# A change to a kernel

A Trainium2 kernel in raw Bass. Each change is traced through the code before it is run; then its result is given, and at the end why.

## The inputs

From the reference program:

~~~python
D_MODEL = 1024
BATCH = 1
SEQ = 512
DEPTH = 2
GRID_W = 64
CTX_LEN = 256
CHUNK = 128
A_GROUPS = 4
A_W = D_MODEL // 2
A_GROUP_DIM = A_W // A_GROUPS
B_HEAD_DIM = 64
B_W = D_MODEL // 2
B_HEADS = B_W // B_HEAD_DIM
WIN_H = 8
WIN_W = 16
MIX_IN = 2 * A_W + 3 * B_W
MIX_OUT = A_W + B_W
CONV_K = 31
CONV_W = D_MODEL
FFN = 4 * D_MODEL
N_EVEN = (DEPTH + 1) // 2
N_ODD = DEPTH // 2
EPS = 1e-6
NEG = -1e30
CHUNK_2 = 64
Q_BLOCK = 128
N_A_LAYERS = DEPTH // 2
N_B_LAYERS = DEPTH - N_A_LAYERS
HEAD_DIM = 64
FOX_HEADS = D_MODEL // HEAD_DIM
DIFF_HEADS = D_MODEL // (2 * HEAD_DIM)
DIFF_V_DIM = 2 * HEAD_DIM
D_FF = 2816
CONV_WIDTH = 3
ROPE_THETA = 10000.0
LN_EPS = 1e-5
RMS_EPS = 1e-5
DN_ALPHA = (2 * DEPTH) ** 0.25
DN_BETA = (8 * DEPTH) ** -0.25
_drawn_inputs = setup_inputs
def setup_inputs(seed=0):
    out = dict(first_inputs(seed))
    for name, value in second_inputs(seed + 1).items():
        if name != "x":
            out[name + "_2"] = value
    return out
def setup_inputs(seed=0):
    import zlib
    import numpy as np
    out = dict(_drawn_inputs(seed))
    spreads = {}
    factors = {'ctx': 83.264,
     'ln_v_g': 23.121,
     'b_sp': 10.768,
     'rpb': 64.0,
     'b_pw1': 8.0,
     'b_dw': 7.974,
     'ln_c_g': 5.343,
     'ln_c_b': 8.0,
     'b_pw2': 8.0,
     'b_lambda_2': 3.184,
     'b_subln_g_2': 83.556,
     'ffn_conv_b_2': 6.414,
     'c_ctx': 8.0}
    for name, (base, spread) in spreads.items():
        noise = np.random.default_rng([zlib.crc32(name.encode()), seed]).standard_normal(out[name].shape)
        drawn = base * np.exp(spread * noise) if base else spread * noise
        out[name] = __import__('jax').numpy.asarray(drawn.astype(out[name].dtype))
    for name, factor in factors.items():
        out[name] = (out[name] * factor).astype(out[name].dtype)
    return out
~~~

## The kernel

This version passes the check below. Parts that the changes do not touch are left out, as marked.

~~~python
import concourse.bass as bass
from concourse import mybir
from contextlib import ExitStack
F32 = mybir.dt.float32
F32R = mybir.dt.float32r
ALU = mybir.AluOpType
ACT = mybir.ActivationFunctionType
AX = mybir.AxisListType
ALPHA = (2 * 2) ** 0.25
NRAW = 4
NHL = 2
NEGV = -1e30
# ... lines 13 to 29 left out
        self.h, self.n, self.at = handle, 0, {}
    def inc(self, *key, by=1):
        self.n += by
        self.at[key] = self.n
        return self.h, by
    def also(self, *key):
        self.at[key] = self.n
    def of(self, *key):
        return self.h, self.at[key] if Signal.sure else self.at.get(key, 0)
    def past(self, *key):
        return self.h, self.at.get(key, 0)
    def now(self):
        return self.h, self.n
# ... lines 43 to 45 left out
    def wait_ge(self, h, v):
        if self.had.get(id(h), 0) < v:
            self.e.wait_ge(h, v)
            self.had[id(h)] = v
class Counting:
    def then_inc(self, h, by):
        return self
    def wait_ge(self, h, v):
        return self
    def matmul(self, *a, **k):
        return self
# ... lines 57 to 59 left out
def program(nc, I, out):
    ctx = ExitStack()
    with ctx:
        base = [(nc.sbuf_base + 31) // 32 * 32]
        def at(name, shape, dt, off):
            return nc.alloc_sbuf_tensor_at(name, shape, dt, offset=off)
        def grab(nbytes):
            o = base[0]
            base[0] += (nbytes + 31) // 32 * 32
            return o
        def sb(name, shape, dt=F32):
            n = 4
            for s in shape[1:]:
                n *= s
            return at(name, shape, dt, grab(n))
        RAW = [sb(f"RAW{i}", [128, 2048]) for i in range(NRAW)]
        WHI = [sb(f"WHI{i}", [128, 2048], F32R) for i in range(NHL)]
# ... lines 77 to 82 stand in the diff
        GHI = at("GHI", [128, 8, 512], F32R, gofs)
        GLO = at("GLO", [128, 8, 512], F32R, gofs + 16384)
# ... lines 85 to 90 stand in the diff
        KC = at("KC", [128, 4, 256], F32, gofs + 24576)
        VCX = at("VCX", [128, 2, 512], F32, gofs + 28672)
        YP = at("YP", [128, 8, 542], F32, gofs)
        QV = at("QV", [128, 4, 1024], F32, qofs)
        ACC = sb("ACC", [128, 2048])
        VEC = sb("VEC", [128, NVEC])
        IDT = sb("IDT", [128, 128])
        ONE = sb("ONE", [128, 128])
        SC = sb("SC", [128, 16])
        MOD = sb("MOD", [128, 96])
        MODC = sb("MODC", [128, 16])
        AB = sb("AB", [128, 64])
        SM = sb("SM", [128, 64])
        CM = sb("CM", [128, 128])
        NRM = sb("NRM", [128, 48])
        sofs = base[0]
        room = nc.sbuf_usable_end - sofs
        assert room >= 16 * 2048, room
        T = [at(f"T{i}", [128, 512], F32, sofs + 2048 * i)[:, :] for i in range(14)]
        S1, S2 = [at(f"S{i + 1}", [128, 512], F32, sofs + 2048 * (14 + i)) for i in range(2)]
        PS = [ctx.enter_context(nc.psum_tensor(f"PS{i}", [128, 512], F32)) for i in range(8)]
# ... lines 112 to 161 left out
        mix("aout", cols(I["a_w_out"], 0, 8, 0, 1024))
        GRP = [(0, 8), (8, 8), (16, 6)]
        def cffn_ws(l):
            ws = []
            for g0, n in GRP:
                ws += [(I["ffn_w_in"][l], 0, 8, [(m * 128, 128), (2816 + m * 128, 128)]) for m in range(g0, g0 + n)]
                ws += cols(I["ffn_w_out"][l], g0 * 128, n, 0, 1024)
            return ws
        mix("cffn0", cffn_ws(0))
        diff_w = []
        for p in range(5):
            if p < 4:
                diff_w += [(w, 0, 8, [(128 * p, 128), (512 + 128 * p, 128)]) for w in (I["kv_w"], I["b_w_q"])]
            if p:
                diff_w += cols(I["kv_w"], 0, 8, 768 + 256 * p, 1024 + 256 * p)
        mix("diff", diff_w)
        mix("bout", cols(I["b_w_out"], 0, 8, 0, 1024))
        mix("cffn1", cffn_ws(1))
        sigs = {}
        def signal(name):
# ... lines 182 to 187 stand in the diff
        l_sw = [signal(f"l_sw{s}") for s in range(2)]
        l_out = [signal(f"l_out{s}") for s in range(3)]
        gemm, stat, spread, mvec, msum, score, trans, pv, conv, row = [
# ... lines 191 to 198 stand in the diff
        GB = (0, 1, 2, 5, 6)
        where = {}
        at_t = lambda name, shape, off: at(name, shape, F32, sofs + off)
        MK, KT, VT, UT, GT, QT = CM, Q1[:, 0:4, :], Q1[:, 4:8, :], G1[:, 0:4, :], G1[:, 4:8, :], G2[:, 0:4, :]
        AOH, AOL = [at(n, [128, 4, 512], F32R, o) for n, o in (("AOH", gofs + 16384), ("AOL", qofs))]
        LNG, WSP, BSP = T[10], T[11], T[12]
        ST6 = at_t("ST6", [128, 256], 19456)
        LA = [[T[0], T[1]], [T[2], T[3]]]
        BH = at_t("BH", [128, 9, 256], 8192)
        PTA = [[T[13], S1[:, :]], [S2[:, :], at_t("PTA", [128, 512], 17408)[:, :]]]
        SA = SM[:, 24:60]
        TILES = ((0, 1), (1, 2), (2, 3), (3, 0))
        VF = [t[:, :] for t in T[0:4]]
# ... lines 212 to 282 left out
        USE = {}
# ... lines 284 to 293 left out
        def src_of(hi, lo, ready, order=range(8)):
# ... lines 295 to 298 left out
        def spec(mean, ecol, A, B, halves=True, keep=True, mods=None):
# ... lines 300 to 304 left out
        TR = {
# ... lines 306 to 319 left out
        def tensor(pe):
# ... lines 321 to 339 left out
            def feat(*a, mid=None, at_k=None, **kw):
                for k in feat_steps(*a, **kw):
                    if k == at_k:
                        mid()
            def feat_steps(n, c0, src, key, by, half=None, N=512, M=128):
                nk = weights[n][1]
                b = where[key] = next_bank()
                pe.wait_ge(*wlo.of(n))
# ... lines 348 to 356 left out
            def lead(us, src, by, half=None, bs=None, mids=None):
                bs = bs or [next_bank() for _ in us]
                s0 = HALF[half].start if half is not None else 0
                w = 256 if half is not None else 512
                for k in range(8):
                    for b, (n, c0, M, key) in zip(bs, us):
                        if k == 0:
                            pe.wait_ge(*wlo.of(n))
                            if half != 1:
                                opened(b)
                        ins = three(PS[b][0:M, s0:s0 + w], n, c0, M, k, src, half, k == 7)
                    if mids and k in mids:
                        mids[k]()
                ins.then_inc(*gemm.inc("lead", us[0][3], half))
                for b, (n, c0, M, key) in zip(bs, us):
                    where[key] = b
                    gemm.also(*key)
                    gemm.also("w", n)
                    free[b] = [(by, key)]
                return bs
# ... lines 377 to 379 left out
            def tok_steps(n, src, tt, key, by):
                i, nk, w = weights[n]
                b = where[key] = next_bank()
                pe.wait_ge(*wlo.of(n))
# ... lines 384 to 401 left out
            def spread_out(b, c, j, n, o=0):
                for q in range(n):
                    ins = pe.e.matmul(PS[b][:, o + q * 128:o + (q + 1) * 128],
                                      NRM[:, c + j + q:c + j + q + 1].to_broadcast([128, 128]), IDT[:, :], start=True, stop=True)
                return ins
            def stats(tr, half):
                q0 = 2 * half
                pe.wait_ge(*total.of(tr, 6, half))
# ... lines 410 to 424 left out
            def spreads(tr, half):
# ... lines 426 to 431 left out
                ins.then_inc(*spread.inc(tr, half))
                free[b] = [(centred, (tr, half, 7))]
            def mod_sums(l, blk):
                pe.wait_ge(*mod.of(l, blk, 7))
# ... lines 436 to 440 left out
                ins.then_inc(*msum.inc(l, blk))
# ... lines 442 to 446 left out
            def pairs(name, n0, nch, src, by, m0=0):
                for c in range(nch):
                    mid = sums_behind(n0 + c)
                    feat(n0 + c, 0, src, (name, m0 + 2 * c), by, mid=mid, at_k=weights[n0 + c][1] - 2 if mid else None)
                    feat(n0 + c, 128, src, (name, m0 + 2 * c + 1), by)
            def head(tr, us0, us1, src, by, n1):
# ... lines 453 to 455 left out
                lead(us1, src, by, 1, b1)
            def tail(tr, name, n0, src, pair, end=False, begun=False):
                if not begun:
                    if pair:
                        lead([(n0, 0, 128, (name, 0, None)), (n0, 128, 128, (name, 1, None))], src, dev)
                    else:
                        feat(n0, 0, src, (name, 0, None), dev)
                        feat(n0, 128, src, (name, 1, None), dev)
                    feat(n0 + 1, 0, src, (name, 2, None), dev)
                    feat(n0 + 1, 128, src, (name, 3, None), dev)
                for half in (0, 1):
                    for m in range(4, 8):
                        mid, at_k = None, None
                        if half and m == 4:
                            mid, at_k = lambda: stats(tr, 0), 3
                        if half and m == 6:
                            mid, at_k = lambda: spreads(tr, 0), 2
                        feat(n0 + m // 2, m % 2 * 128, src, (name, m, half), dev, half=half, mid=mid, at_k=at_k)
                    gemm.also("free", tr, half)
                if end:
# ... lines 476 to 522 stand in the diff
                n = n0 + 2 + cc
                for m in (2 * cc, 2 * cc + 1):
                    feat(n, m % 2 * 128, h, ("v", m), aev if m % 2 else dev)
                for tt in range(2):
                    tok(n, hc, tt, ("vc", cc, tt), aev)
                mid = sums_behind(n)
                if mid:
                    mid()
            gemm.also("ctx")
            for m in range(2):
                feat(n0 + 4, m * 128, h, ("q", m), aev)
                for tt in (2 * m, 2 * m + 1):
                    b = where["vt", tt] = next_bank()
                    opened(b)
                    for f in range(4):
                        pe.wait_ge(*(aev if f % 2 else dev).of("v", f))
                        ins = pe.e.transpose(PS[b][:, f * 128:(f + 1) * 128], VF[f][:, tt * 128:(tt + 1) * 128], IDT[:, :])
# ... lines 540 to 545 left out
            def between():
# ... lines 547 to 554 left out
                for ms, ks in (((0, 1), (4, 5)), ((2,), (4, 5)), ((0, 1, 2), (0, 1, 2, 3))):
                    for k in ks:
                        for m in ms:
                            if k == 4:
                                where["wout", m, None] = places[m]
                                opened(places[m])
                                pe.wait_ge(*wlo.of(nw + m // 2))
# ... lines 562 to 767 left out
            def b_scores(i):
# ... lines 769 to 777 left out
                for o in (0, 1):
                    pe.e.matmul(PS[o][:, nk - 128:nk], IDR[:, :], CMR[:, :], start=False, stop=True,
                                skip_group_check=True).then_inc(*score.inc("b", i, o))
# ... lines 781 to 935 left out
            def c_spread(p, o):
                pe.wait_ge(*norm.of("c", p, "y"))
                opened(3)
                spread_out(3, 0, 8 + 4 * o, 4).then_inc(*spread.inc("c", p, o))
# ... lines 940 to 974 left out
            pe.wait_ge(*wlo.of(nb + 1))
# ... lines 976 to 995 left out
        def scalar(act):
            def split(n):
                i, nk, w = weights[n]
                act.wait_ge(*raw[i % NRAW].of(i))
                act.wait_ge(*gemm.past("w", n - NHL))
                act.e.activation(WHI[n % NHL][:, 0:nk * w], RAW[i % NRAW][:, 0:nk * w], ACT.Copy).then_inc(*whi.inc(n))
            def ahead(n):
                if n + 1 < len(weights):
                    split(n + 1)
            def copy(key, dst, M=128, N=512, name=None, func=ACT.Copy, s0=0, view=lambda x: x, **kw):
                act.wait_ge(*gemm.of(*key))
                act.e.activation(dst, view(PS[where[key]][0:M, s0:s0 + N]), func, **kw).then_inc(*aev.inc(*(name or key)))
            def feed(tr, m, half):
                sl = slice(0, 512) if half is None else HALF[half]
                act.wait_ge(*dev.of("x", tr, m, half))
                if m == 0:
# ... lines 1012 to 1014 left out
                    act.e.activation(S2[:, :], X[:, 0, :], ACT.Square).then_inc(*square.inc(tr, 0, None))
                    return
                q = FEEDS.index((m, half))
                if q >= 4:
                    pm, ph = FEEDS[q - 4]
                    act.wait_ge(*(stat.of(tr, ph) if pm == 7 else total.of(tr, pm, ph)))
                act.e.activation(sq_tile(m, half), X[:, m, sl], ACT.Square).then_inc(*square.inc(tr, m, half))
            def apply(tr, half, k):
                sp, sl = TR[tr], HALF[half]
# ... lines 1024 to 1027 left out
                act.wait_ge(*centred.of(tr, half, k))
                if sp["mods"] and k == 0 and half == 0:
                    act.wait_ge(*ab.of(tr))
                if sp["keep"]:
                    act.e.activation(X[:, k, sl], CT[q % 4], f, **kw).then_inc(*affine.inc(tr, half, k, "x"))
                else:
                    if q >= 4:
                        act.wait_ge(*hlo.of(tr, (q - 4) % 8, (q - 4) // 8))
                    act.e.activation(CY[q % 4], CT[q % 4], f, **kw).then_inc(*affine.inc(tr, half, k, "x"))
                if sp["halves"]:
                    act.wait_ge(*gemm.of("free", tr, half))
                    act.e.activation(HHI[:, k, sl], CT[q % 4], f, **kw).then_inc(*affine.inc(tr, half, k, "h"))
# ... lines 1040 to 1061 left out
                        apply(tr, 0, 2 * m - 11)
                    if evac:
                        evac(m, 1)
                    feed(tr, m, 1)
                for k in range(4, 8):
                    apply(tr, 0, k)
            act.wait_ge(*l_vec.of(0))
            act.e.activation(SM[:, 0:16], VEC[:, VC["c"]:VC["c"] + 16], ACT.Sigmoid).then_inc(*small_a.inc("sig"))
            act.wait_ge(*l_x.of(0))
            act.e.activation(S2[:, :], X[:, 0, :], ACT.Square).then_inc(*square.inc("x0", 0))
            for k in range(1, 8):
                if k > 4:
                    act.wait_ge(*total.of("x0", k - 4))
# ... lines 1075 to 1112 stand in the diff
                for tt in range(2):
                    copy(("vc", cc, tt), VCX[:, tt, cc * 256:(cc + 1) * 256], N=256)
            def queries(m):
                copy(("q", m), by_columns(QT[:, m, :], 16), view=lambda x: by_columns(x, 16, True), scale=-0.125)
            def bias_of(n):
                p, v, o = BIAS[n]
                act.e.dma_start(BH[:, n % 8, :], I["rpb"][2 * p + o, v, :, :]).then_inc(*l_bh[n % 8].inc(n, by=16))
            act.wait_ge(*hlo.of("cx", 7))
            act.wait_ge(*total.of("cx", 7))
            for m in range(8):
                bias_of(m)
            ahead(n + 4)
            act.wait_ge(*gemm.of("ctx"))
# ... lines 1126 to 1128 left out
            def a_exp(i, o):
                x = 8 * (2 * (i % 2) + o)
                act.wait_ge(*soft.of("a", i, o, "add"))
                act.e.activation(LA[i % 2][o], LA[i % 2][o], ACT.Exp, scale=-1.0, bias=SA[:, x:x + 1],
                                 accum_out=SA[:, x + 1:x + 2]).then_inc(*ex.inc("a", i, o))
            def a_put(i, o):
# ... lines 1135 to 1137 left out
                act.e.activation(PTA[i % 2][o], PS[(2, 3)[o]][:, :], ACT.Copy).then_inc(*put.inc("a", i, o))
            def a_high(p):
                act.wait_ge(*pv.of("a", 4 * p + 3))
                act.e.activation(by_columns(AOH[:, p, :], 16, True), by_columns(PS[6][:, :], 16), ACT.Copy).then_inc(*half_a.inc("ao", p))
# ... lines 1142 to 1154 left out
            for i in range(19):
# ... lines 1156 to 1177 left out
                if i >= 15:
# ... lines 1179 to 1181 left out
                    act.e.activation(HHI[:, g, :], UT[:, g, :], ACT.Copy).then_inc(*half_a.inc("a", g))
            tail("t0", "wout", stage["wout"], begun=True)
            def ffn(l, tr, after):
                n = stage["ffn%d" % l]
                for qd in range(4):
# ... lines 1187 to 1189 left out
                    for m in range(8):
# ... lines 1191 to 1193 left out
                        if q >= 3:
                            act.wait_ge(*ff.of("sq", l, q - 3))
                        copy((name, m), T[q % 3], name=("z", l, q))
                        aev.also(name, m)
                        act.wait_ge(*ff.of("sq", l, q))
                        if m == 0:
                            act.wait_ge(*gemm.past("gfree", l, qd))
                        act.e.activation(GHI[:, m, :], T[3 + q % 3], ACT.Copy).then_inc(*half_a.inc("g", l, q))
# ... lines 1202 to 1220 left out
            def glu(m):
                if m >= 3:
                    act.wait_ge(*ff.of("glu", m - 3, 0))
                copy(("glu", m, 1), T[m % 3], func=ACT.Sigmoid, bias=V("b_pw1", 8 + m))
            head("t1", n)
            act.wait_ge(*ff.of("sq", 0, 31))
            glu(0)
            act.wait_ge(*msum.of(1, 2))
# ... lines 1229 to 1236 left out
            def cv_out(i):
                m = CONVS[i][0]
                act.wait_ge(*conv.of(i))
                act.e.activation(CO[:, m, :], PS[where["cv", m]][:, :], ACT.Identity, bias=V("b_dw", m)).then_inc(*aev.inc("cv", m))
# ... lines 1241 to 1248 left out
            for q, m in enumerate(CV_ORDER):
                act.wait_ge(*(aev.of("cv", m) if m in (5, 6) else tap.of("add") if m == 7 else tap.of(m, 30)))
# ... lines 1251 to 1253 left out
            for k in range(8):
                act.wait_ge(*centred.of("cv", k, 1))
# ... lines 1256 to 1303 left out
            def b_put(i, o):
# ... lines 1305 to 1309 left out
                act.e.activation(PTBS[o][:, 0:t + 1, t * 128:(t + 1) * 128], s, ACT.Copy).then_inc(*put.inc("b", i, o))
            for hh in (0, 1):
                ckb(hh)
            for i in range(34):
# ... lines 1314 to 1322 left out
                if i % 4 == 1 and i >= 5:
                    p = i // 4 - 1
                    act.wait_ge(*pv.of("b", p))
                    act.e.activation(GHI[:, p, :], PS[6][:, :], ACT.Copy).then_inc(*half_a.inc("bo", p))
# ... lines 1327 to 1336 left out
            def cffn(l, tr, after):
                n = stage["cffn%d" % l]
                for gi, (g0, cnt) in enumerate(GRP):
                    for mm in range(cnt):
# ... lines 1341 to 1345 left out
                        for u in range(2):
                            q = 2 * m + u
                            if q >= 3:
                                act.wait_ge(*ff.of("c3", l, q - 3))
                            copy(("c", l, m, u), T[q % 3])
                        za = ZC[2 * m % 5]
                        act.wait_ge(*ff.of("c3", l, 2 * m))
                        act.e.activation(za, za, ACT.Silu).then_inc(*small_a.inc("silu", l, m))
                        act.wait_ge(*ff.of("prod", l, m))
                        if mm == 0:
                            act.wait_ge(*gemm.past("cfree", l, gi))
                        act.e.activation(GHI[:, mm, :], za, ACT.Copy).then_inc(*half_a.inc("c", l, m))
# ... lines 1358 to 1388 left out
            def c_put(i, o):
# ... lines 1390 to 1393 left out
                act.e.activation(PTCS[o][:, 0:t + 1, t * 128:(t + 1) * 128],
                                 PS[(2, 7)[o]][:, 0:(t + 1) * 128].rearrange("p (j q) -> p j q", q=128),
                                 ACT.Copy).then_inc(*put.inc("c", i, o))
# ... lines 1397 to 1401 left out
            def c_high(p, o):
                act.wait_ge(*soft.of("sub", p, o))
                act.e.activation(GHI[:, p + 4 * o, :], OS[o], ACT.Copy).then_inc(*half_a.inc("co", p, o))
# ... lines 1405 to 1441 left out
                apply("t7", 1, k)
        def vector(dve):
            def split(n):
                i, nk, w = weights[n]
                dve.wait_ge(*whi.of(n))
                dve.wait_ge(*raw[i % NRAW].of(i))
                dve.wait_ge(*gemm.past("w", n - NHL))
                dve.e.tensor_tensor(WLO[n % NHL][:, 0:nk * w], RAW[i % NRAW][:, 0:nk * w], WHI[n % NHL][:, 0:nk * w],
                                    ALU.subtract).then_inc(*wlo.inc(n))
            late = []
            def modulate(n):
                for i, l, blk, kt in mods_behind[n]:
# ... lines 1454 to 1460 stand in the diff
                        dve.wait_ge(*mod.now())
                        dve.e.scalar_tensor_tensor(out=ACC[:, :], in0=r, scalar=SC[:, kt:kt + 1], in1=ACC[:, :],
                                                   op0=ALU.mult, op1=ALU.add).then_inc(*mod.inc(l, blk, kt))
                    if kt == 7:
                        late.append((l, blk))
            def columns():
                while late:
                    l, blk = late.pop(0)
                    c = 48 * l + 16 * blk
                    dve.wait_ge(*msum.of(l, blk))
                    dve.e.tensor_tensor(MOD[:, c:c + 16], PS[where["mod", l, blk]][:, 0:16], VEC[:, VC["b_mod"] + c:VC["b_mod"] + c + 16],
                                        ALU.add).then_inc(*mcol.inc(l, blk))
            def ahead(n):
                modulate(n)
                if n + 1 < len(weights):
                    split(n + 1)
            def copy(key, dst, *w, M=128, N=512, scale=None, view=lambda x: x):
# ... lines 1478 to 1504 left out
            def stats(tr, half):
# ... lines 1506 to 1509 left out
                dve.wait_ge(*spread.past(prev, half))
                if TR[tr]["mean"]:
# ... lines 1512 to 1515 left out
                    dve.e.scalar_tensor_tensor(out=v, in0=PS[3][:, q0:q0 + 2], scalar=1.0 / 1024, in1=a2, op0=ALU.mult,
                                               op1=ALU.subtract).then_inc(*norm.inc(tr, half, "read"))
# ... lines 1518 to 1523 left out
            def feed(tr, m, half):
# ... lines 1525 to 1527 left out
                if TR[tr]["mean"]:
                    if m == 1:
# ... lines 1530 to 1532 left out
                        dve.e.tensor_tensor(S1[:, :], X[:, 0, :], X[:, 1, :], ALU.add).then_inc(*total.inc(tr, "mean", 1))
                    else:
                        dve.wait_ge(*total.now())
                        dve.wait_ge(*dev.of("x", tr, m, half))
                        dve.e.tensor_tensor(S1[:, sl], S1[:, sl], X[:, m, sl], ALU.add).then_inc(*total.inc(tr, "mean", m, half))
                dve.wait_ge(*square.of(tr, m, half))
                dve.wait_ge(*total.now())
                dve.e.tensor_tensor(S2[:, sl], S2[:, sl], sq_tile(m, half), ALU.add).then_inc(*total.inc(tr, m, half))
            def low(tr, half, k):
                sl = HALF[half]
                q = 8 * half + k
                dve.wait_ge(*affine.of(tr, half, k, "h"))
# ... lines 1545 to 1547 left out
                dve.e.tensor_tensor(HLO[:, k, sl], y, HHI[:, k, sl], ALU.subtract).then_inc(*hlo.inc(tr, k, half))
            def apply(tr, half, k):
                sp, b, sl = TR[tr], (4, 7)[half], HALF[half]
                q = 8 * half + k
                if sp["mods"] and k == 0 and half == 0:
                    l, wh, s = sp["mods"]
                    c = 48 * l + 8 * s
                    for blk in range(3):
                        dve.wait_ge(*mcol.of(l, blk))
                    dve.wait_ge(*affine.past(before_of(tr), 1, 7, "h"))
                    dve.wait_ge(*affine.past("x0", 7, "h"))
                    g0 = NG + 16 * l + 8 * wh
                    dve.e.scalar_tensor_tensor(out=AB[:, 16:24], in0=MOD[:, c:c + 8], scalar=1.0, in1=VEC[:, g0:g0 + 8],
                                               op0=ALU.add, op1=ALU.mult).then_inc(*ab.inc(tr))
                t = CT[q % 4]
                dve.wait_ge(*spread.of(tr, half))
                if q >= 4:
                    dve.wait_ge(*affine.of(tr, *divmod(q - 4, 8), "h" if sp["halves"] else "x"))
                else:
                    dve.wait_ge(*affine.past(before_of(tr), 1, 4 + q, "h"))
                if sp["mean"]:
                    dve.e.tensor_tensor(t, X[:, k, sl], PS[b][:, 256:512], ALU.subtract).then_inc(*centred.inc(tr, half, k, "c"))
                    dve.wait_ge(*centred.now())
                    dve.e.tensor_tensor(t, t, PS[b][:, 0:256], ALU.mult).then_inc(*centred.inc(tr, half, k))
                else:
                    dve.e.tensor_tensor(t, X[:, k, sl], PS[b][:, 0:256], ALU.mult).then_inc(*centred.inc(tr, half, k))
# ... lines 1574 to 1622 left out
            def scaled(tr, name, al):
                def upd(m, half):
                    w = 512 if half is None else 256
                    sl = slice(0, 512) if half is None else HALF[half]
                    dve.wait_ge(*gemm.of(name, m, half))
                    dve.wait_ge(*dev.now())
                    dve.wait_ge(*hlo.now())
                    dve.wait_ge(*affine.past(before_of(tr) if tr else "", 1, 7, "x"))
                    dve.e.scalar_tensor_tensor(out=X[:, m, sl], in0=X[:, m, sl], scalar=al, in1=PS[where[name, m, half]][:, 0:w],
                                               op0=ALU.mult, op1=ALU.add).then_inc(*dev.inc(name, m, half))
                    dev.also("x", tr, m, half)
                return upd
            dve.wait_ge(*small_a.of("sig"))
            dve.e.tensor_tensor(SC[:, :], SM[:, 0:16], VEC[:, VC["c"]:VC["c"] + 16], ALU.mult).then_inc(*mcol.inc("sc"))
            for k in range(1, 8):
                dve.wait_ge(*square.of("x0", k))
                dve.wait_ge(*total.now())
# ... lines 1640 to 1652 stand in the diff
            dve.e.scalar_tensor_tensor(out=AB[:, 0:8], in0=MOD[:, 8:16], scalar=1.0, in1=VEC[:, NG:NG + 8], op0=ALU.add,
# ... lines 1654 to 1682 stand in the diff
            for m in range(4):
                if m < 3:
                    dve.wait_ge(*gemm.of("k", 2))
                copy(("k", m), KT[:, m, :])
            columns()
            ahead(n + 1)
            for cc in range(2):
                ahead(n + 2 + cc)
                by_keys(2 * cc)
                columns()
            ahead(n + 4)
            columns()
# ... lines 1695 to 1698 left out
            def a_min(i, o):
# ... lines 1700 to 1703 left out
                dve.wait_ge(*bias.of(n_))
# ... lines 1705 to 1716 left out
            def a_low(p):
                dve.wait_ge(*half_a.of("ao", p))
                dve.e.tensor_tensor(by_columns(AOL[:, p, :], 16, True), by_columns(PS[6][:, :], 16),
                                    by_columns(AOH[:, p, :], 16, True), ALU.subtract).then_inc(*soft.inc("aout", p))
# ... lines 1721 to 1747 left out
            def g_low(g):
                dve.wait_ge(*half_a.of("a", g))
                dve.wait_ge(*gemm.of("win"))
                dve.e.tensor_tensor(HLO[:, g, :], UT[:, g, :], HHI[:, g, :], ALU.subtract).then_inc(*soft.inc("au", g))
            dve.wait_ge(*affine.of("cx", 7, "h"))
# ... lines 1753 to 1780 left out
            def ffn(l, tr, after):
                n = stage["ffn%d" % l]
                for qd in range(4):
# ... lines 1784 to 1786 left out
                    for m in range(8):
# ... lines 1788 to 1793 left out
                        if q >= 3:
                            dve.wait_ge(*ff.of("g", l, (q - 3) // 8, (q - 3) % 8))
# ... lines 1796 to 1800 left out
                        dve.e.tensor_tensor(GLO[:, m, :], y, GHI[:, m, :], ALU.subtract).then_inc(*ff.inc("g", l, qd, m))
# ... lines 1802 to 1804 left out
                    else:
                        for m in range(8):
# ... lines 1807 to 1811 left out
                            dve.e.scalar_tensor_tensor(out=X[:, m, :], in0=PS[where[("o", l, qd), m]][:, :], scalar=mcol_of(l, 5)(m),
                                                       in1=X[:, m, :], op0=ALU.mult, op1=ALU.add).then_inc(*dev.inc(("o", l, qd), m))
# ... lines 1814 to 1817 left out
            def one_tap(m, j):
                c = VEC[:, WD + m * 31 + j:WD + m * 31 + j + 1]
                if j == 0:
                    dve.wait_ge(*ff.of("glu", m, 0))
                    dve.e.tensor_scalar(CO[:, m, :], YP[:, m, 0:512], c, V("b_dw", m), ALU.mult, ALU.add).then_inc(*tap.inc(m, j))
                else:
                    dve.wait_ge(*tap.of(m, j - 1))
                    dve.e.scalar_tensor_tensor(out=CO[:, m, :], in0=YP[:, m, j:j + 512], scalar=c, in1=CO[:, m, :], op0=ALU.mult,
                                               op1=ALU.add).then_inc(*tap.inc(m, j))
# ... lines 1827 to 1963 left out
            def cffn(l, tr, after):
                n = stage["cffn%d" % l]
                for gi, (g0, cnt) in enumerate(GRP):
# ... lines 1967 to 2002 left out
                    else:
                        for m in range(8):
# ... lines 2005 to 2008 left out
                            dve.wait_ge(*hlo.of(tr, 7, 1))
                            dve.wait_ge(*affine.of(tr, 1, 7, "x"))
# ... lines 2011 to 2017 left out
            dve.e.tensor_tensor(SM[0:64, 16:17], V("lam", 0, 64), V("lam", 1, 64), ALU.mult).then_inc(*small_d.inc("lam", 0))
            dve.e.tensor_tensor(SM[0:64, 17:18], V("lam", 2, 64), V("lam", 3, 64), ALU.mult).then_inc(*small_d.inc("lam", 1))
            def rope(key):
                q = ROPES.index(key)
                dst = (G1 if key[0] == "dq" else G2)[:, key[1], :]
# ... lines 2023 to 2026 left out
                dve.e.tensor_tensor(SWS[q % 2], SWS[q % 2], halves[0], ALU.mult).then_inc(*ff.inc("sin", q))
                dve.wait_ge(*aev.of(*key))
                dve.e.tensor_tensor(dst, dst, RC, ALU.mult).then_inc(*ff.inc("cos", q))
                dve.wait_ge(*ff.now())
                dve.e.tensor_tensor(halves[1], SWS[q % 2], halves[1], ALU.add).then_inc(*ff.inc("rope", q))
# ... lines 2032 to 2034 left out
            dve.e.tensor_tensor(SM[:, 20:21], SM[:, 19:20], SM[:, 18:19], ALU.subtract).then_inc(*small_d.inc("lam", 2))
            dve.wait_ge(*small_d.now())
            dve.e.tensor_scalar(SM[:, 21:22], SM[:, 20:21], -LAM_INIT, None, ALU.add).then_inc(*small_d.inc("lam", 3))
            dve.e.tensor_scalar(SM[:, 22:23], V("subln_g"), 1.0 - LAM_INIT, None, ALU.mult).then_inc(*small_d.inc("lam", 4))
# ... lines 2039 to 2042 left out
            dve.wait_ge(*small_d.now())
            def c_max(i, c):
# ... lines 2045 to 2048 left out
                for o in (0, 1):
                    dve.wait_ge(*soft.of("c", i, c, o, "mask"))
                    dve.e.tensor_reduce(SD[:, x + o:x + o + 1], PS[o][:, 0:nk], AX.X, ALU.max, negate=True).then_inc(
# ... lines 2052 to 2069 left out
            def c_rms(p):
# ... lines 2071 to 2073 left out
                dve.wait_ge(*(spread.of("c", p - 1, 1) if p else spread.of("t5", 1)))
# ... lines 2075 to 2080 left out
            def c_sub(p, o):
                dve.wait_ge(*spread.of("c", p, o))
# ... lines 2083 to 2085 left out
            def c_low(p, o):
                dve.wait_ge(*half_a.of("co", p, o))
                dve.e.tensor_tensor(GLO[:, p + 4 * o, :], OS[o], GHI[:, p + 4 * o, :], ALU.subtract).then_inc(*soft.inc("cout", 2 * p + o))
# ... lines 2089 to 2130 left out
        def gpsimd(pool):
            pool.e.memset(ONE[:, :], 1.0).then_inc(*one.inc(0))
            pool.wait_ge(*hlo.of("cx", 7))
            pool.wait_ge(*total.of("cx", 7))
            pool.e.memset(BH[:, 8, :], 0.0).then_inc(*bias.inc("zero"))
            for n in range(24):
# ... lines 2137 to 2139 left out
                for x, j in enumerate(TILES[(0, 1, 3)[v]]):
                    B = BH[:, n % 8, 128 * x:128 * x + 128]
                    M = MK[:, 32 * v + 16 * x:32 * v + 16 * x + 16]
                    B = B.rearrange("p (e r c) -> p e r c", e=2, c=8)
                    M = M.rearrange("p (e c) -> p e c", e=2).unsqueeze(2).to_broadcast([128, 2, 8, 8])
                    pool.e.tensor_tensor(B, M, B, ALU.subtract).then_inc(*bias.inc(n))
            pool.wait_ge(*gemm.of("gdone", 0))
            pool.e.memset(YP[:, :, 0:15], 0.0).then_inc(*pad.inc(0))
            pool.e.memset(YP[:, :, 527:542], 0.0).then_inc(*pad.inc(1))
        def sync(sp):
            def fetch(i):
                if i >= len(chunks):
# ... lines 2152 to 2177 stand in the diff
            def swap(key):
                q, src = ROPES.index(key), (G1 if key[0] == "dq" else G2)[:, key[1], :]
                sp.wait_ge(*aev.of(*key))
                if q >= 2:
                    sp.wait_ge(*ff.of("rope", q - 2))
                for qd in range(4):
                    b = qd ^ 1
                    load(l_sw[q % 2], SWS[q % 2][32 * qd:32 * qd + 32, :, :],
                         src[32 * b:32 * b + 32, :].rearrange("p (a c) -> p a c", a=2), key)
            swaps = {}
            for c, key in [(0, ("dk", 0)), (0, ("dk", 4)), (1, ("dq", 0)), (1, ("dq", 4))] + [u[:2] for u in DIFF_UNITS]:
                if key[0] != "dv":
                    swaps.setdefault(weights[stage["diff"] + c + 2][0] + NRAW, []).append(key)
            i = 12
            cut = {"bh": weights[stage["wout"]][0] + NRAW + 1, "cm": weights[stage["wout"] + 1][0] + NRAW + 1}
            while i < len(chunks):
                if i == cut["bh"]:
                    sp.wait_ge(*bias.of(23))
                    load(l_cm, CM[:, :], I["cmask"])
                if i == weights[stage["diff"] + 1][0] + NRAW:
                    sp.wait_ge(*small_a.of("silu", 0, 21))
                    sp.wait_ge(*ff.of("c", 0, 2, 5))
# ... lines 2200 to 2206 left out
            sp.wait_ge(*affine.of("t7", 0, 7, "x"))
            load(l_out[0], outs[:, :, HALF[0]], X[:, :, HALF[0]])
            for c in range(2):
                sp.wait_ge(*affine.of("t7", 1, 4 * c + 3, "x"))
                load(l_out[1 + c], outs[:, 4 * c:4 * c + 4, HALF[1]], X[:, 4 * c:4 * c + 4, HALF[1]])
            for s in l_out:
                sp.wait_ge(*s.of(0))
# ... lines 2214 to 2234 left out
def kernel(**inputs):
# ... lines 2236 to 2238 left out
    A = {k: np.asarray(v) for k, v in inputs.items()}
# ... lines 2240 to 2299 left out
    I = {k[3:]: nc.dram_tensor(k, v.shape, mybir.dt.from_np(v.dtype), kind="ExternalInput").ap() for k, v in arrays.items()}
# ... lines 2301 to 2304 left out
~~~

## The check

Each version is built for the chip and then run in the instruction-level simulator with its race detector on. The run must end, and the outputs must be finite and agree with the reference within bounds. A version can fail by a data race, a semaphore race, a deadlock, NaN or inf, wrong values, a read of memory that it has not written, or a refusal by the build. The simulator fills memory that was never written with NaN and refuses most reads of bytes that still belong to an earlier tile.

## Change 1, to the kernel above

~~~diff
--- before.py
+++ after.py
@@ -77,6 +77,7 @@
         WLO = [sb(f"WLO{i}", [128, 2048], F32R) for i in range(NHL)]
         X = sb("X", [128, 8, 512])
         HHI = sb("HHI", [128, 8, 512], F32R)
+        hofs = base[0]
         HLO = sb("HLO", [128, 8, 512], F32R)
         gofs = grab(32768)
         qofs = grab(16384)
@@ -85,6 +86,9 @@
         G1 = at("G1", [128, 8, 512], F32, gofs)
         G2 = at("G2", [128, 8, 512], F32, gofs + 16384)
         Q1 = at("Q1", [128, 8, 512], F32, qofs)
+        FIRST = [at(f"FIRST{i}", [128, 2048], F32, gofs + 8192 * i) for i in range(4)]
+        XN = at("XN", [128, 8, 512], F32, hofs)
+        CN = at("CN", [128, 8, 256], F32, gofs + 16384)
         CX = at("CX", [128, 8, 256], F32, gofs)
         HCHI = at("HCHI", [128, 8, 256], F32R, gofs + 8192)
         HCLO = at("HCLO", [128, 8, 256], F32R, gofs + 16384)
@@ -182,6 +186,7 @@
             sigs[name] = Signal(ctx.enter_context(nc.semaphore(name)))
             return sigs[name]
         raw = [signal(f"raw{s}") for s in range(NRAW)]
+        l_first = [signal(f"l_first{s}") for s in range(4)]
         (l_vec, l_idt, l_x, l_mk, l_cx, l_lng, l_wsp, l_bsp, l_cm, l_rc, l_rs) = [
             signal("l_" + n) for n in ("vec", "idt", "x", "mk", "cx", "lng", "wsp", "bsp", "cm", "rc", "rs")]
         l_bh = [signal(f"l_bh{s}") for s in range(8)]
@@ -191,8 +196,8 @@
             signal("p_" + n) for n in ("gemm", "stat", "spread", "mvec", "msum", "score", "trans", "pv", "conv", "row")]
         whi, aev, square, affine, ex, put, half_a, small_a, diag = [
             signal("a_" + n) for n in ("whi", "ev", "square", "affine", "exp", "put", "hi", "small", "diag")]
-        wlo, dev, total, norm, centred, hlo, ff, mod, mcol, ab, soft, tap, small_d = [
-            signal("d_" + n) for n in ("wlo", "ev", "total", "norm", "centred", "hlo", "ff", "mod", "mcol", "ab", "soft",
+        wlo, dev, total, norm, centred, hlo, ff, mod, mcol, ab, soft, tile, tap, small_d = [
+            signal("d_" + n) for n in ("wlo", "ev", "total", "norm", "centred", "hlo", "ff", "mod", "mcol", "ab", "soft", "tile",
                                        "tap", "small")]
         one, bias, pad = [signal("g_" + n) for n in ("one", "bias", "pad")]
         HALF = (slice(0, 256), slice(256, 512))
@@ -476,47 +481,44 @@
                     stats(tr, 1)
             pe.wait_ge(*mcol.of("sc"))
             SC2 = SC[:, :].rearrange("p (j k) -> p k j", j=2)
-            MB = (0, 1, 2, 5)
             for kt in range(8):
-                pe.wait_ge(*raw[kt % NRAW].of(kt))
-                for q in range(4):
-                    ins = pe.e.matmul(PS[MB[q]][0:2, :], SC2[:, kt, :], RAW[kt % NRAW][:, q * 512:(q + 1) * 512],
-                                      start=kt == 0, stop=kt == 7)
+                pe.wait_ge(*(raw[kt] if kt < 4 else l_first[kt - 4]).of(kt))
+                w = (RAW + FIRST)[kt]
+                for m in range(16):
+                    ins = pe.e.matmul(PS[7][:, 2 * m:2 * m + 2], w[:, m * 128:(m + 1) * 128], SC2[:, kt, :],
+                                      start=kt == 0 and m == 0, stop=kt == 7, skip_group_check=True)
                 ins.then_inc(*mvec.inc(kt))
-                if kt == 5:
+                if kt == 4:
                     pe.wait_ge(*total.of("x0", 7))
                     pe.wait_ge(*one.of(0))
                     for q in range(4):
                         ins = ones_sum(PS[3][:, q:q + 1], S2[:, q * 128:(q + 1) * 128], q == 0)
                     ins.then_inc(*stat.inc("x0"))
                     free[3] = [(norm, ("x0", "read"))]
-            pe.wait_ge(*norm.of("x0", "y"))
-            pe.wait_ge(*l_idt.of(0))
-            spread_out(4, 0, 4, 4).then_inc(*spread.inc("x0"))
-            free[4] = [(centred, ("x0", 7))]
-            for q in range(4):
-                pe.wait_ge(*(aev if q % 2 else dev).of("mrow", q))
-                free[MB[q]] = []
-            for m in range(16):
-                ins = pe.e.transpose(PS[7][:, 2 * m:2 * m + 2], ACC[0:2, m * 128:(m + 1) * 128], IDT[0:2, 0:2])
-            ins.then_inc(*msum.inc("first"))
+                if kt == 5:
+                    pe.wait_ge(*norm.of("x0", "y"))
+                    pe.wait_ge(*l_idt.of(0))
+                    spread_out(4, 0, 4, 4).then_inc(*spread.inc("x0"))
+                    free[4] = [(centred, ("x0", 7))]
             free[7] = [(mcol, ("first",))]
             h = src_of(HHI, HLO, ready_all(hlo, "x0"))
             hc = src_of(HCHI, HCLO, ready_all(hlo, "cx"))
             n0 = stage["win"]
-            def norm_ctx():
+            def sums_ctx():
                 pe.wait_ge(*total.of("cx", 7))
                 opened(3)
                 for q in range(2):
                     ins = ones_sum(PS[3][:, q:q + 1], S1[:, q * 128:(q + 1) * 128], q == 0)
                 ins.then_inc(*stat.inc("cx"))
                 free[3] = [(norm, ("cx", "read"))]
+            def spread_ctx():
                 pe.wait_ge(*norm.of("cx", "y"))
                 opened(4)
                 spread_out(4, 24, 4, 2).then_inc(*spread.inc("cx"))
                 free[4] = [(centred, ("cx", 7))]
-            lead([(n0, 0, 128, ("k", 0)), (n0, 128, 128, ("k", 1)), (n0 + 1, 0, 128, ("k", 2))], h, dev, mids={5: norm_ctx})
-            feat(n0 + 1, 128, h, ("k", 3), dev)
+            lead([(n0, 0, 128, ("k", 0)), (n0, 128, 128, ("k", 1))], h, dev)
+            feat(n0 + 1, 0, h, ("k", 2), dev, mid=sums_ctx, at_k=3)
+            feat(n0 + 1, 128, h, ("k", 3), dev, mid=spread_ctx, at_k=1)
             for m in range(4):
                 feat(n0 + m // 2, m % 2 * 128, hc, ("kc", m), aev, N=256)
             for cc in range(2):
@@ -1075,38 +1077,29 @@
                 act.e.activation(SQ[k % 4], X[:, k, :], ACT.Square).then_inc(*square.inc("x0", k))
             n = stage["win"]
             split(n)
-            for q in (1, 3):
-                act.wait_ge(*mvec.of(7))
-                act.e.activation(ACC[0:2, q * 512:(q + 1) * 512], PS[(0, 1, 2, 5)[q]][0:2, :], ACT.Copy).then_inc(*aev.inc("mrow", q))
+            def high(name, hi, x, A, B, N, ks):
+                for k in ks:
+                    act.wait_ge(*centred.of(name, k))
+                    act.wait_ge(*ab.of("first"))
+                    act.e.activation(hi[:, k, :], x[:, k, :], ACT.Identity, scale=A(k), bias=B(k)).then_inc(*affine.inc(name, k, "h"))
+            high("x0", HHI, XN, lambda k: AB[:, k:k + 1], lambda k: MOD[:, k:k + 1], 512, range(4))
             ahead(n)
-            def full_apply(name, hi, A, B, N, func2=None, w=()):
-                for k in range(8):
-                    act.wait_ge(*centred.of(name, k))
-                    if k == 0:
-                        for s, key in w:
-                            act.wait_ge(*s.of(*key))
-                    if k >= 3:
-                        act.wait_ge(*hlo.of(name, k - 3))
-                    elif name == "cx":
-                        act.wait_ge(*hlo.of("x0", 5 + k))
-                    act.e.activation(T[3 + k % 3][:, 0:N], T[k % 3][:, 0:N], ACT.Identity, scale=A(k), bias=B(k)).then_inc(
-                        *affine.inc(name, k, "x"))
-                    act.e.activation(hi[:, k, :], T[k % 3][:, 0:N], ACT.Identity, scale=A(k), bias=B(k)).then_inc(
-                        *affine.inc(name, k, "h"))
-            full_apply("x0", HHI, lambda k: AB[:, k:k + 1], lambda k: MOD[:, k:k + 1], 512, w=[(ab, ("first",))])
+            high("x0", HHI, XN, lambda k: AB[:, k:k + 1], lambda k: MOD[:, k:k + 1], 512, range(4, 8))
             act.wait_ge(*l_cx.of(0))
-            act.wait_ge(*dev.of("mrow", 2))
             act.e.activation(S1[:, 0:256], CX[:, 0, :], ACT.Square).then_inc(*square.inc("cx", 0))
             for k in range(1, 8):
-                act.wait_ge(*total.of(*(("cx", k - 4) if k > 4 else ("x0", k + 3))))
+                if k > 4:
+                    act.wait_ge(*total.of("cx", k - 4))
                 act.e.activation(SQ[k % 4][:, 0:256], CX[:, k, :], ACT.Square).then_inc(*square.inc("cx", k))
-            full_apply("cx", HCHI, lambda k: AB[:, 8 + k:9 + k], lambda k: MODC[:, k:k + 1], 256)
+            high("cx", HCHI, CN, lambda k: AB[:, 8 + k:9 + k], lambda k: MODC[:, k:k + 1], 256, range(8))
             def by_keys(m):
+                act.wait_ge(*hlo.of("cx", 7))
                 for dst, src in ((slice(0, 2), slice(0, 8, 7)), (slice(2, 8), slice(1, 7))):
                     copy(("v", m), by_columns(VF[m], 8)[:, dst], view=lambda x: by_columns(x, 8, True)[:, src])
             for m in range(4):
                 copy(("kc", m), KC[:, m, :], N=256)
-            ahead(n + 1)
+                if m == 1:
+                    ahead(n + 1)
             for cc in range(2):
                 ahead(n + 2 + cc)
                 by_keys(2 * cc + 1)
@@ -1454,7 +1447,7 @@
                     r = RAW[i % NRAW][:, :]
                     dve.wait_ge(*raw[i % NRAW].of(i))
                     if kt == 0:
-                        dve.wait_ge(*(msum.of("first") if (l, blk) == (0, 1) else msum.of(0, 1) if (l, blk) == (0, 2)
+                        dve.wait_ge(*(mcol.of("first") if (l, blk) == (0, 1) else msum.of(0, 1) if (l, blk) == (0, 2)
                                       else msum.of(0, 2) if blk == 0 else msum.of(l, blk - 1)))
                         dve.e.tensor_scalar(ACC[:, :], r, SC[:, 0:1], None, ALU.mult).then_inc(*mod.inc(l, blk, kt))
                     else:
@@ -1640,13 +1633,13 @@
                 dve.e.tensor_tensor(S2[:, :], S2[:, :], SQ[k % 4], ALU.add).then_inc(*total.inc("x0", k))
             mean_square(3, 0, 4, 1024, 0, ("x0",), ("x0",))
             n = stage["win"]
+            for k in range(8):
+                dve.wait_ge(*spread.of("x0"))
+                dve.e.tensor_tensor(XN[:, k, :], X[:, k, :], PS[4][:, :], ALU.mult).then_inc(*centred.inc("x0", k))
             split(n)
-            for q in (0, 2):
-                dve.wait_ge(*mvec.of(7))
-                dve.e.tensor_copy(ACC[0:2, q * 512:(q + 1) * 512], PS[(0, 1, 2, 5)[q]][0:2, :]).then_inc(*dev.inc("mrow", q))
             m2 = PS[7][:, 0:32].rearrange("p (m j) -> p j m", j=2)
             bm0 = VEC[:, VC["b_mod"]:VC["b_mod"] + 16]
-            dve.wait_ge(*msum.of("first"))
+            dve.wait_ge(*mvec.of(7))
             dve.e.tensor_tensor(MOD[:, 0:16], m2[:, 0, :], bm0, ALU.add).then_inc(*mcol.inc(0, 0))
             dve.e.tensor_tensor(MODC[:, 0:16], m2[:, 1, :], bm0, ALU.add).then_inc(*mcol.inc("first"))
             dve.wait_ge(*mcol.now())
@@ -1654,29 +1647,28 @@
                                        op1=ALU.mult).then_inc(*ab.inc("x"))
             dve.e.scalar_tensor_tensor(out=AB[:, 8:16], in0=MODC[:, 8:16], scalar=1.0, in1=VEC[:, NG:NG + 8], op0=ALU.add,
                                        op1=ALU.mult).then_inc(*ab.inc("first"))
+            def first_low(name, hi, lo, x, A, B, N):
+                dve.wait_ge(*ab.of("first"))
+                for k in range(8):
+                    t = T[k % 3][:, 0:N]
+                    if k >= 3:
+                        dve.wait_ge(*hlo.of(name, k - 3))
+                    dve.wait_ge(*centred.of(name, k))
+                    dve.e.tensor_scalar(t, x[:, k, :], A(k), B(k), ALU.mult, ALU.add).then_inc(*tile.inc(name, k))
+                    dve.wait_ge(*tile.now())
+                    dve.wait_ge(*affine.of(name, k, "h"))
+                    dve.e.tensor_tensor(lo[:, k, :], t, hi[:, k, :], ALU.subtract).then_inc(*hlo.inc(name, k))
+            first_low("x0", HHI, HLO, XN, lambda k: AB[:, k:k + 1], lambda k: MOD[:, k:k + 1], 512)
             ahead(n)
-            def full_apply(name, x, hi, lo, N):
-                def low_(k):
-                    dve.wait_ge(*affine.of(name, k, "h"))
-                    dve.e.tensor_tensor(lo[:, k, :], T[3 + k % 3][:, 0:N], hi[:, k, :], ALU.subtract).then_inc(*hlo.inc(name, k))
-                for k in range(8):
-                    dve.wait_ge(*spread.of(name))
-                    if k >= 3:
-                        dve.wait_ge(*affine.of(name, k - 3, "h"))
-                    elif name == "cx":
-                        dve.wait_ge(*affine.of("x0", k + 5, "h"))
-                    dve.e.tensor_tensor(T[k % 3][:, 0:N], x[:, k, :], PS[4][:, 0:N], ALU.mult).then_inc(*centred.inc(name, k))
-                    if k >= 2:
-                        low_(k - 2)
-                low_(6)
-                low_(7)
-            full_apply("x0", X, HHI, HLO, 512)
             for k in range(1, 8):
                 dve.wait_ge(*square.of("cx", k))
                 dve.wait_ge(*total.now())
                 dve.e.tensor_tensor(S1[:, 0:256], S1[:, 0:256], SQ[k % 4][:, 0:256], ALU.add).then_inc(*total.inc("cx", k))
             mean_square(3, 24, 2, 1024, 0, ("cx",), ("cx",))
-            full_apply("cx", CX, HCHI, HCLO, 256)
+            for k in range(8):
+                dve.wait_ge(*spread.of("cx"))
+                dve.e.tensor_tensor(CN[:, k, :], CX[:, k, :], PS[4][:, 0:256], ALU.mult).then_inc(*centred.inc("cx", k))
+            first_low("cx", HCHI, HCLO, CN, lambda k: AB[:, 8 + k:9 + k], lambda k: MODC[:, k:k + 1], 256)
             def by_keys(m):
                 for dst, src in ((slice(0, 2), slice(0, 8, 7)), (slice(2, 8), slice(1, 7))):
                     copy(("v", m), by_columns(VF[m], 8)[:, dst], view=lambda x: by_columns(x, 8, True)[:, src])
@@ -2152,26 +2144,30 @@
                     return
                 nk, n, pieces = chunks[i]
                 s = i % NRAW
-                j = i - NRAW
-                if 0 <= j < 8:
-                    sp.wait_ge(*mvec.of(j))
-                elif j in USE:
-                    sig, key = USE[j]
+                if 8 <= i < 12:
+                    sp.wait_ge(*mvec.of(i - 8))
+                elif i >= 12:
+                    sig, key = USE[i - NRAW]
                     sp.wait_ge(*sig.of(*key))
+                place, landed = (FIRST[s], l_first[s]) if 4 <= i < 8 else (RAW[s], raw[s])
                 for a, m, src in pieces:
-                    dst = RAW[s][:, :] if nk == 0 else RAW[s][:, 0:nk * n].rearrange("p (k c) -> p k c", c=n)[:, :, a:a + m]
-                    sp.e.dma_start(dst, src).then_inc(*raw[s].inc(i, by=16))
+                    dst = place[:, :] if nk == 0 else place[:, 0:nk * n].rearrange("p (k c) -> p k c", c=n)[:, :, a:a + m]
+                    sp.e.dma_start(dst, src).then_inc(*landed.inc(i, by=16))
             def load(sig, dst, src, *key):
                 sp.e.dma_start(dst, src).then_inc(*sig.inc(*(key or (0,)), by=16))
             load(l_vec, VEC[:, :], I["vec"])
-            for i in range(NRAW):
+            fetch(0)
+            fetch(1)
+            load(l_x, X[:, :, :], I["xT"].rearrange("(k p) t -> p k t", p=128))
+            fetch(2)
+            load(l_idt, IDT[:, :], I["ident"])
+            for i in (3, 4, 5, 8, 6, 7, 11):
                 fetch(i)
-            load(l_idt, IDT[:, :], I["ident"])
-            load(l_x, X[:, :, :], I["xT"].rearrange("(k p) t -> p k t", p=128))
-            for i in range(NRAW, 12):
-                fetch(i)
+            sp.wait_ge(*mvec.of(4))
             load(l_mk, MK[:, 0:96], I["nmask"])
             load(l_cx, CX[:, :, :], I["ctxT"].rearrange("(k p) t -> p k t", p=128))
+            fetch(9)
+            fetch(10)
             load(l_lng, LNG[:, :], I["ln_v_g"].partition_broadcast(128))
             load(l_wsp, WSP[:, :], I["w_spT"])
             load(l_bsp, BSP[0:1, :], I["b_sp"])
~~~

### Trace

1. The hunks in order.
 - Buffers: `FIRST` is four 8192-byte slabs over gofs to gofs+32768. `XN` lies on HLO's bytes. `CN` lies at gofs+16384, on HCLO's bytes.
 - Signals: four `l_first` and one `tile`. The keys `mrow` and msum `first` go.
 - PE: the first modulation product goes transposed into PS[7], with stationary weights and a moving operand of two columns. The x0 sums move to kt 4 and the x0 spread to kt 5. `norm_ctx` is split in two, and `lead` shrinks to two units.
 - ACT: `high` replaces `full_apply`, several waits go, and `ahead(n + 1)` moves behind kc 1.
 - DVE: XN and CN products, `first_low` through T[0..2], and `modulate` waits on mcol.
 - SP: a new fetch order, with chunks 4..7 in FIRST.

2. Is the new product right? At kt=0, m=0 `start` is true and clears the written-bits of bank 7 on all four quadrants. m=1..15 at kt=0 have start false and bits clear, so they overwrite. kt=1..7 find the bits set and add. The Trainium skill's PSUM page describes exactly this idiom of one clearing matmul with disjoint columns after it. Output [128,2] at columns 2m, 2m+1 is the sum over the k rows of w[k, 128m+p]·SC[k, j]. That is the layout `m2` reads as "p (m j) -> p j m". The middle matmuls into PS[3] and PS[4] touch other banks and do not clear bank 7.

3. Who reads PS[7], and when? DVE waits `mvec.of(7)`, whose increment sits on the last of the 128 matmuls. `free[7]` names mcol ("first",), incremented after both reads. Banks 0, 1, 2 and 5 are no longer touched by this part, so the removed `free[MB[q]] = []` loses no reader. Bank 6 never had such a line and was opened the same way, though the initial value of `free` is left out.

4. Do the fetches deadlock? SP issues 0, 1, x, 2, ident, 3, 4, 5, then 8 behind mvec(0). That needs chunk 0 and SC only. Next come 6 and 7 without a wait, then 11 behind mvec(3). `sp.wait_ge(*mvec.of(4))` needs chunk 4, already issued; PE increments mvec(4) before it waits for `total.of("x0", 7)`. At kt 5 PE waits for norm and ident; DVE's `mean_square` stands before any split, ACT's squares stand before split(n), and x has been requested. Then kt 6 and 7 run. No cycle.

5. Are the raw semaphores counted right? raw[0] has chunk 0 at 16 and chunk 8 at 32; raw[3] has 3 and 11; raw[1] has 1 then 9, then 13. Each second DMA is behind the mvec of the reader of the first. l_first[s] gets a single DMA. Chunks 12 on use `USE[i - NRAW]`, beginning at USE[8]. The body of USE is left out; a missing key would raise an error, but a chunk without a releasing reader would also have had no guard on its slot.

6. Does CX land on live weights? CX covers gofs..+8192, FIRST[0], chunk 4; SP has waited mvec(4). HCHI covers FIRST[1], and ACT writes it after `ab.of("first")`, which follows DVE's wait on mvec(7). CN covers FIRST[2] and is written by DVE later than that wait. KC and VCX cover FIRST[3] and are written by ACT after the same ab. All closed.

7. Is XN overwritten too soon? HLO[k] is written after `tile.now()`, so DVE's read of XN[k] is complete, and after `affine.of(name, k, "h")`, so ACT's read is complete. XN[k] is written before by DVE and guarded with `centred.of(name, k)`. The same lines cover CN against HCLO. PE reads HLO through hlo keys, so it never sees XN.

8. Can T[0..2] be rewritten under a reader? k=3 waits hlo(0), and k=7 waits hlo(4). The cx pass has no wait for k=0..2 on x0's last low parts. DVE has however waited `spread.of("cx")`; PE emits that inside `feat(n0+1,128)`, after `lead` over h, which waits all of hlo x0. So T[0..2] are idle. VF is T[0:4]: ACT's `by_keys` waits `hlo.of("cx", 7)`, and DVE's follows gemm v, behind kc, which needed hlo cx.

9. The dropped ACT waits: cx squares k=1..4 no longer wait total x0. ACT has passed `centred.of("x0", 7)`. PE waited `total.of("x0", 7)` before stat, then norm, spread and centred, so every SQ read has completed. The wait on `dev.of("mrow", 2)` stood before the S1 write; that same chain lies before the new S1 write, and x0's printed sum is in S2, not S1.

10. Is `high` ready for its scalars? `ab.of("first")` follows `mcol.now()`, so AB, MOD and MODC are complete. DVE's first_low waits the same value before using AB and MOD as pointers; both are fp32 [128,1], legal in one tensor_scalar. ACT rounds into F32R HHI; DVE forms t separately, and hi plus lo gives t whatever small rounding differs between engines.

11. Do the PE middles lock? `sums_ctx` at k=3 of k2 needs total cx. DVE reaches it after first_low x0 and ahead(n). Modulate waits `mcol.of("first")`, already done, and its chunks; SP waits only on mvec up to 4 before them. split(n+1) waits gemm "w", n−1, which is before any weight of this stage. ACT's squares need l_cx, behind mvec(4). `spread_ctx` then needs norm cx and, through `opened(4)`, centred x0, which is already reached. Both k indices lie within nk=8.

12. Does ACT's earlier `ahead(n + 1)` hang? It splits n+2 into the WHI slot of n, behind the last use of n, kc 1. ACT has just copied kc 1, so that has ended. DVE's k copies need gemm k2 and free banks 1 and 2 for kc 1 and 2. DVE reaches them after first_low cx, which needs only ACT's high cx. No cycle.

13. Do the LNG, WSP and BSP loads come too early? They now follow mvec(4) instead of mvec(7). They land in T[10..12], and SQ's definition is left out. cx squares used SQ after these loads were issued in the old order too, with no wait on them, so SQ cannot lie there without an earlier race. The total of new space is nil, since every new tensor is an alias.

14. In ACC, the old transposes are gone; `modulate` at kt 0 is the first writer, so waiting on mcol is enough. Later `msum` keys are untouched. `affine.past("x0", 7, "h")` still finds its key, and no printed line still asks for an "x" entry of x0 or cx.

15. Nothing found leads to a failure. The riskiest access is HLO written over XN, closed by `dve.wait_ge(*affine.of(name, k, "h"))` together with `tile.now()`. Next is CX over FIRST[0], closed by `sp.wait_ge(*mvec.of(4))`. The remaining risk lies in left-out lines that might still name a removed key. The forecast is a pass.

Verdict before the run: it passes the check (chance of passing: 87 in 100).

### Result

The version passed the check. It also gave the right result on a Trainium2 chip.

## Why change 1 passed

A near version failed with a data race:

~~~text
RaceCondition: Single-core race (core 0)
READ(CN_70) without proper synchronization with prior op WRITE(CN_70) which is DVE instruction #70, but this READ is only synchronized with DVE instructions through #69.
Prior Instruction I-3751 : DVE TensorTensor wait:S[p_spread]>=2 out=[dt.float32@CN_70_set:[[2048, 128], [1, 256]]] in=[dt.float32@CX_71_set:[[2048, 128], [1, 256]], dt.float32@PS4_set:[[512, 128], [1, 256]]] op=AluOpType.mult  update:S[d_centred]++1
[cut]
~~~

From that version to this one:

~~~diff
--- before.py
+++ after.py
@@ -1654,4 +1654,5 @@
                     if k >= 3:
                         dve.wait_ge(*hlo.of(name, k - 3))
+                    dve.wait_ge(*centred.of(name, k))
                     dve.e.tensor_scalar(t, x[:, k, :], A(k), B(k), ALU.mult, ALU.add).then_inc(*tile.inc(name, k))
                     dve.wait_ge(*tile.now())
~~~

The easiest place to break is DVE reading on its own engine what it has just written. For "cx" the loop fills `CN` with `dve.e.tensor_tensor(CN[:, k, :], ...)`, and `first_low` at once reads `x[:, k, :]`. Its opening `dve.wait_ge(*ab.of("first"))` orders nothing here: that value was reached before the "x0" pass, and `wait_ge` skips a value already held. In the "x0" pass the same wait comes after the `XN` writes, so it likely covers them.

`dve.wait_ge(*centred.of(name, k))` closes the gap, and the near version differs only by lacking it. Its message shows I-3751, a DVE TensorTensor writing `CN` with `update:S[d_centred]++1`, as DVE instruction #70, while the READ is synchronized only through #69. The wait on `p_spread` shown there likely marks k=0, the first trip. The reader is cut off; likely it is the `tensor_scalar` in `first_low`.

The rule nearest to it is on the Trainium skill's VectorE page: the drain after every Vector instruction does not make a same-engine read after write safe. The message agrees.

`XN` over HLO and `CX` over `FIRST[0]` are kept by the `tile`, `affine` and `mvec` waits.

The trace in hindsight. The forecast was right. Step 7 decided it: it names `centred.of(name, k)` as the guard of the `XN` reads and extends it to `CN`, which is the line the near version lacked. It gives this a clause and ranks the HLO overwrite as the riskiest access; the near run shows the `CN` read failing without its wait. Step 13 rested on an inference about the unprinted place of SQ, step 5 on the unprinted `USE`, step 3 on the unprinted start of `free`, and step 12 on the unprinted order of `next_bank`. The pass settles in the simulator the doubt about removed keys and those four places.

To carry over. When a change makes Vector write a buffer and then read it on the same engine, check that a wait that covers the write, or an explicit drain, stands before the read on every pass. A wait whose value was already reached in an earlier pass orders nothing new.
